# Decoder layer with latent attention, a state-space mixer and gated FFN

A Trainium2 kernel in Tile, and a series of changes to it. Each change is traced through the code, then its result is given.

The kernel runs one layer over 1024 tokens, with float32 operands split into a high float32r part and a low remainder so that three matmuls, as in `mm3`, form one product. In the final stage, rows of `g_d` meet `wdn` through seven products of blocks or their sums, `P1` to `P7`, over 11 pairs in two chunks. A Python loop walks `steps`: before step `k` it issues the sums booked in `before`, then the splits that `prepare_to(k)` brings forward, then the matmuls on TensorE. The tiles `X[i, p_]` with `i` from 1 to 4 have six slots per tag, and the last 18 splits are assigned by `places`, some of them to the slots of used-up `X` tiles. Tile derives the waits between engines from what each instruction reads and writes, and a slot passes on only after the last reader of its tile.

## The inputs

The reference program's inputs, by name, type and shape:

~~~text
x: float32 [1, 1024, 1024]
positions: int32 [1, 1024]
norm_mix_pre: float32 [1, 1024]
norm_mix_post: float32 [1, 1024]
norm_ffn_pre: float32 [1, 1024]
norm_ffn_post: float32 [1, 1024]
w_in: float32 [1, 1024, 2212]
mla_q_norm: float32 [1, 256]
mla_w_q_up: float32 [1, 256, 768]
mla_kv_norm: float32 [1, 128]
mla_w_kv_up: float32 [1, 128, 1024]
sc_conv_w: float32 [1, 3, 256]
ssd_conv_w: float32 [1, 4, 768]
ssd_conv_b: float32 [1, 768]
ssd_dt_bias: float32 [1, 4]
ssd_a_log: float32 [1, 4]
ssd_d: float32 [1, 4]
ssd_norm: float32 [1, 256]
w_out: float32 [1, 1024, 1024]
ffn_w_up: float32 [1, 1024, 5632]
ffn_conv_w: float32 [1, 3, 5632]
ffn_conv_b: float32 [1, 5632]
ffn_w_down: float32 [1, 2816, 1024]
~~~

## The kernel

This version passes the check below. Parts that the changes do not touch are left out, as marked.

~~~python
import math
from contextlib import ExitStack
import concourse.bass as bass
import concourse.tile as tile
from concourse import mybir
from concourse._compat import with_exitstack
F32 = mybir.dt.float32
F32R = mybir.dt.float32r
BF16 = mybir.dt.bfloat16
I32 = mybir.dt.int32
AF = mybir.ActivationFunctionType
ALU = mybir.AluOpType
PSUM = bass.MemoryType.PSUM
DRAM = bass.MemoryType.DRAM
D = 1024
T = 1024
H = 8
NOPE = 64
ROPE = 32
QK = NOPE + ROPE
VD = 64
FFN = 2816
EPS = 1e-6
SCALE = QK ** -0.5
NEG = -1e30
KD = D // 128
NT = T // 128
NJ = FFN // 128
NQ = 420
_COLS = {}
# ... lines 31 to 35 left out
NCP = _n
@with_exitstack
def trunk(ctx: ExitStack, tc: tile.TileContext, x, xt, pos, cp, cst, amask, gains, wqkv, win, wqn, wqr, wkn,
# ... lines 39 to 41 left out
    def newpool(stack, name, bufs=1, **kw):
        if kw.get("space") is not DRAM:
            kw.setdefault("reuse_waits", "tile")
        return stack.enter_context(tc.tile_pool(name=name, bufs=bufs, **kw))
# ... lines 46 to 49 left out
    cpt = const.tile([128, NCP], F32, name="cpt")
    ct = const.tile([128, 384], F32, name="ct")
    post = const.tile([128, NT], I32, name="post")
# ... lines 53 to 56 left out
    ones = const.tile([128, 2], F32, name="ones")
    dve.memset(ones, 1.0)
    def par(name, i=0, w=1):
        c = _COLS[name] + i
        return cpt[:, c:c + w]
    def load_raw(src, w=1024):
        if more and more[2] % 3 == 2:
            raw = more[0].tile([128, 1024], F32, name="xraw")
        else:
            raw = wst.tile([128, 1024], F32, name="raw", bufs=2)
        if more:
            more[2] += 1
        sp.dma_start(out=raw[:, 0:w], in_=src)
        return raw
    more = []
    def split_w(raw, w=1024, eng=None):
        if more and more[1] % 4 == 3:
            hi = more[0].tile([128, 1024], F32R, name="xhi")
            lo = more[0].tile([128, 1024], F32R, name="xlo")
        else:
            hi = wst.tile([128, 1024], F32R, name="whi", bufs=3)
            lo = wst.tile([128, 1024], F32R, name="wlo", bufs=3)
        if more:
            more[1] += 1
        act.copy(hi[:, 0:w], raw[:, 0:w])
        (eng or pool).tensor_tensor(out=lo[:, 0:w], in0=raw[:, 0:w], in1=hi[:, 0:w].bitcast(F32), op=ALU.subtract)
        return hi, lo
    def load_w(src, w=1024):
        return split_w(load_raw(src, w), w)
    def mm3(ps, ah, al, bh, bl, start, stop):
        pe.matmul(ps, ah, bh, start=start, stop=False)
        pe.matmul(ps, ah, bl, start=False, stop=False)
        return pe.matmul(ps, al, bh, start=False, stop=stop)
    def rsqrt(sp_, v, n, tag, bufs=2):
        y = sp_.tile([128, n], F32, name=tag + "_y", bufs=bufs)
        t = sp_.tile([128, n], F32, name=tag + "_t", bufs=bufs)
# ... lines 93 to 102 left out
    def rsqrt_act(sp_, v, n, tag, bufs=2):
        y = sp_.tile([128, n], F32, name=tag + "_y", bufs=bufs)
        t = sp_.tile([128, n], F32, name=tag + "_t", bufs=bufs)
        act.activation(t, v, AF.Sqrt)
        dve.reciprocal(out=y, in_=t)
        dve.tensor_tensor(out=t, in0=y, in1=y, op=ALU.mult)
        dve.scalar_tensor_tensor(out=t, in0=t, scalar=-0.5, in1=v, op0=ALU.mult, op1=ALU.mult)
        dve.scalar_tensor_tensor(out=y, in0=t, scalar=1.5, in1=y, op0=ALU.add, op1=ALU.mult)
        return y
# ... lines 112 to 115 left out
    for i in range(4, 8):
        y[i] = yA.tile([128, T], F32, name=f"y{i}")
    acts = ExitStack()
    keep = newpool(acts, "keep")
    qkvT = [keep.tile([128, 2, T], F32R, name="a8", bufs=3) for _ in range(3)]
# ... lines 121 to 123 left out
    def bank(tag="sk"):
        return psA.tile([128, 512], F32, name=tag)
    ah = newpool(a, "ah", side="right")
    hh = ah.tile([128, KD, T], F32R, name="hh")
    hl = ah.tile([128, KD, T], F32R, name="hl")
    al = newpool(a, "al")
    rB = al.tile([128, T], F32, name="rB")
    cq_ss = al.tile([128, 2 * NT], F32, name="cq_ss")
    x_ss = al.tile([128, NT], F32, name="x_ss")
    crs = ExitStack()
    crp = newpool(crs, "crp")
    craw = crp.tile([128, NT, NQ], F32, name="craw")
    rope_d = dram.tile([32, T], F32, name="rope_d")
    krope_d = dram.tile([32, 2, T], F32, name="krope_d")
    qrope_d = dram.tile([2, 128, 2, T], F32, name="qrope_d")
    def mean_square(t):
        xk = st1.tile([128, D], F32, name="xk", bufs=4)
        junk = st1.tile([128, D], BF16, name="junk", bufs=1)
        sp.dma_start(out=xk, in_=x[t * 128:(t + 1) * 128, :])
        act.activation(junk, xk, AF.Square, accum_out=x_ss[:, t:t + 1])
    def angles():
        pf = al.tile([128, NT], F32, name="pf")
        dve.tensor_copy(pf, post)
        ang = al.tile([128, NT, 16], F32, name="ang")
# ... lines 148 to 150 left out
        nn = al.tile([128, NT, 16], F32, name="nn")
# ... lines 152 to 160 left out
        sc = al.tile([128, NT, 32], F32, name="sc")
        hs = al.tile([128, NT, 16], F32, name="hs")
# ... lines 163 to 167 left out
    with ExitStack() as g0:
# ... lines 169 to 171 left out
        zero = st.tile([128, 420], F32R, name="zero", bufs=1)
# ... lines 173 to 175 left out
        for k in range(KD):
            wr = st.tile([128, NQ], F32, name="wr", bufs=2)
            wh = st.tile([128, NQ], F32R, name="wh", bufs=2)
            wl = st.tile([128, NQ], F32R, name="wl", bufs=2)
            xr = st.tile([128, T], F32, name="xr", bufs=2)
# ... lines 181 to 208 left out
    if True:
        ms = small.tile([128, NT], F32, name="ms")
        dve.tensor_scalar(out=ms, in0=x_ss, scalar1=1.0 / D, scalar2=EPS, op0=ALU.mult, op1=ALU.add)
        rx = rsqrt(small, ms, NT, "rs")
    def col_to_rows(col, n, stack_pool, dst, tag):
        pt = bank()
        pe.transpose(pt[0:n, 0:128], col, ident)
        sb = stack_pool.tile([n, 128], F32, name="c_sb")
        dr = dram.tile([n, 128], F32, name=tag + "_dr")
        dve.tensor_copy(sb, pt[0:n, 0:128])
        sp.dma_start(out=dr, in_=sb)
        sp.dma_start(out=dst, in_=dr.rearrange("a b -> (a b)").partition_broadcast(dst.shape[0]))
    col_to_rows(rx, NT, small, rB, "rx")
    with ExitStack() as g2:
        st = newpool(g2, "st2")
        tb = st.tile([32, T], F32, name="tb")
# ... lines 225 to 230 left out
        jk = st.tile([128, 256], BF16, name="jk")
# ... lines 232 to 235 left out
        v2 = st.tile([128, 2, NT], F32, name="v2")
        r2 = st.tile([128, NT], F32, name="r2")
# ... lines 238 to 264 left out
        kr = st.tile([128, NT, 32], F32, name="kr")
        ko = st.tile([128, NT, 32], F32, name="ko")
        kt = st.tile([128, NT, 16], F32, name="kt")
# ... lines 268 to 274 left out
        ks = st.tile([32, 2, T], F32R, name="ks")
# ... lines 276 to 283 left out
        dtv = al.tile([128, NT, 4], F32, name="dtv")
# ... lines 285 to 289 left out
    xbc = [xp.tile([128, 2, T], F32, name=f"xbc{i}") for i in range(3)]
    marks = []
    def in_tile(src, after=None):
# ... lines 293 to 300 left out
        u = ut.tile([128, T], F32, name="u")
# ... lines 302 to 305 left out
    def taps(dst, u, wname, i, width):
        for s in range(1, width):
            dve.scalar_tensor_tensor(out=dst[:, s:T], in0=u[:, 0:T - s], scalar=par(wname, i * width + width - 1 - s),
                                     in1=dst[:, s:T], op0=ALU.mult, op1=ALU.add)
    dve.tensor_tensor(out=dtv, in0=dtv, in1=par("dtb", 0, 4).unsqueeze(1).broadcast_to([128, NT, 4]), op=ALU.add)
    dtf = dtv.rearrange("p c h -> p (c h)")
    e = al.tile([128, 32], F32, name="e")
    s_ = al.tile([128, 32], F32, name="s_")
    s2 = al.tile([128, 32], F32, name="s2")
    po = al.tile([128, 32], F32, name="po")
# ... lines 316 to 327 left out
    av = al.tile([128, 4], F32, name="av")
    act.activation(av, par("alog", 0, 4), AF.Exp)
    adt = al.tile([128, NT, 4], F32, name="adt")
# ... lines 331 to 335 left out
    acs = al.tile([128, 32], F32, name="acs")
# ... lines 337 to 339 left out
    acr = al.tile([32, 128], F32, name="acr")
    dve.tensor_copy(acr, pa2[0:32, 0:128])
    acs_d = dram.tile([NT, 4, 128], F32, name="acs_d")
    sp.dma_start(out=acs_d.rearrange("c h l -> (c h) l"), in_=acr)
    for i in range(6):
        u = in_tile(win[i], last_sq if i == 2 else None)
        if i == 1:
            tc.add_manual_dep(first_tr.ins, marks[2].ins.name,
                              mybir.DependencyInfo(mybir.DependencyClass.NoSync, mybir.DependencyReason.DATA),
                              reason="the norms of c_q and c_kv take that long")
        acc = ut.tile([128, T], F32, name="acc", bufs=1)
# ... lines 351 to 356 left out
    with ExitStack() as g4:
        st = newpool(g4, "st4")
        tb = [st.tile([128, T], F32, name=f"tb{i}") for i in range(2)]
# ... lines 360 to 366 left out
        for hf in range(2):
# ... lines 368 to 373 left out
            for j in range(2):
                t1 = st.tile([128, 512], F32, name="t1", bufs=2)
                t2 = st.tile([128, 512], F32, name="t2", bufs=1)
                qr = st.tile([128, 2, 512], F32R, name="qr", bufs=2)
# ... lines 378 to 388 left out
    vs = sd.tile([128, NT], F32, name="vs")
    for c in range(NT):
        cs = slice(c * 128, (c + 1) * 128)
        aB = sd.tile([128, 4, 128], F32, name="aB", bufs=2)
        sp.dma_start(out=aB, in_=acs_d[c].rearrange("h l -> (h l)").partition_broadcast(128))
        eB = sd.tile([128, 4, 128], F32, name="eB")
        act.activation(eB, aB, AF.Exp)
        dg = sd.tile([128, 4, 128], F32, name="dg", bufs=2)
# ... lines 397 to 405 left out
        xd = sd.tile([128, 4, 64], F32, name="xd", bufs=2)
        dve.tensor_tensor(out=xd, in0=px[:, 0:256].rearrange("p (h q) -> p h q", h=4),
                          in1=dtv[:, c, :].unsqueeze(2).broadcast_to([128, 4, 64]), op=ALU.mult)
        if c < NT - 1:
            bt = sd.tile([128, 256], F32, name="bt")
            act.copy(bt, px[:, 256:512])
            xe = sd.tile([128, 4, 64], F32, name="xe")
# ... lines 413 to 416 left out
        M = dg
# ... lines 418 to 421 left out
        if c > 0:
            Cd = sd.tile([128, 4, 128], F32, name="Cd")
# ... lines 424 to 432 left out
        if c < NT - 1:
# ... lines 434 to 437 left out
            new = sd.tile([128, 4, 64], F32, name="prev", bufs=2)
# ... lines 439 to 449 left out
        sq = sd.tile([128, 2, 128], F32, name="sq")
# ... lines 451 to 456 left out
    col_to_rows(rs, NT, small, rB2 := sd.tile([128, T], F32, name="rB2"), "r2")
# ... lines 458 to 461 left out
    for i in range(2):
# ... lines 463 to 465 left out
        acc = ut.tile([128, T], F32, name="acc", bufs=1)
# ... lines 467 to 472 left out
    for i in range(4):
        y[i] = yB.tile([128, T], F32, name=f"y{i}")
    b = ExitStack()
    psb = newpool(b, "psb", bufs=2, space=PSUM)
    def sbank(tag):
        return psb.tile([128, 512], F32, name=tag, bufs={"po": 1, "pt": 3, "S": 4}[tag])
    vp = newpool(b, "vp")
    bk = newpool(b, "bk")
    Kt = [bk.tile([QK + 32 * i, 2, T], F32R, name=f"K{i}") for i in range(2)]
    Qt = [bk.tile([QK + 32 * i, 2, T], F32R, name=f"Q{i}") for i in range(2)]
# ... lines 483 to 485 left out
    mstrip = bk.tile([128, T], F32, name="mstrip")
# ... lines 487 to 489 left out
    pdz = [[bk.tile([128, 512], F32R, name=f"pd{i}{j}") for j in range(2)] for i in range(2)]
# ... lines 491 to 493 left out
    lsum = bk.tile([128, H, NT], F32, name="lsum")
    wvb = [bk.tile([128, 512], F32R, name=f"wv{i}") for i in range(2)]
# ... lines 496 to 498 left out
    def values(q, V, g):
        t = 2 * g
        pv = sbank("pt")
        for u in range(2):
            ts = slice((t + u) * 128, (t + u + 1) * 128)
            ds = slice(q * 256, (q + 1) * 256)
            mm3(pv[:, u * 256:(u + 1) * 256], kvT[:, 0, ts], kvT[:, 1, ts], wvb[0][:, ds], wvb[1][:, ds], True,
                True)
        pvv = pv.rearrange("p (u h d) -> p u h d", u=2, h=4)
        act.copy(V[:, t:t + 2, :, 0:64], pvv)
        dve.tensor_tensor(out=V[:, t:t + 2, :, 64:128], in0=pvv, in1=V[:, t:t + 2, :, 0:64].bitcast(F32),
                          op=ALU.subtract)
# ... lines 511 to 515 left out
    stage = {}
    def first_rows(K, hf, src):
        ts = slice(hf * 512, (hf + 1) * 512)
        act.copy(K[0:64, 0, ts], src[0:64, :])
        return dve.tensor_tensor(out=K[0:64, 1, ts], in0=src[0:64, :], in1=K[0:64, 0, ts].bitcast(F32),
                                 op=ALU.subtract)
    def project(pr):
        cs = slice(pr * 128, (pr + 1) * 128)
        kst = wk_.tile([128, T], F32, name="kst")
        qst = wk_.tile([128, T], F32, name="qst")
# ... lines 526 to 549 left out
    def prepare(h):
# ... lines 551 to 553 left out
        K, Q = Kt[eo], Qt[eo]
# ... lines 555 to 563 left out
    def a8(own):
        return own.tile([128, 4, 512], F32R, name="a8", bufs=3 if own is keep else 11)
    ysp = {}
    def split_y(tp, kh, own):
        ts = slice(tp * 256, (tp + 1) * 256)
        w_ = ysp[tp, kh] = a8(own)
        for k in range(4):
            act.copy(w_[:, k, 0:256], y[4 * kh + k][:, ts])
            dve.tensor_tensor(out=w_[:, k, 256:512], in0=y[4 * kh + k][:, ts], in1=w_[:, k, 0:256].bitcast(F32),
                              op=ALU.subtract)
    def scores(h, g):
        K, Q = Kt[h % 2], Qt[h % 2]
        P = []
        wide = g > 1
        m = wk_.tile([128, 2 + 2 * wide], F32, name=f"m{wide}", bufs=4)
        for jj in range(2):
# ... lines 580 to 582 left out
            p = wk_.tile([128, T], F32, name="P", bufs=7)
            first = n if n <= 512 else min(512, n - 256)
            for c, (c0, e_) in enumerate(((0, first), (first, n - first))[:1 + wide]):
                S = sbank("S")
# ... lines 587 to 600 left out
    def transposed(P, g, kk):
# ... lines 602 to 610 left out
        else:
            pth = wk_.tile([128, 512], F32R, name="pth", bufs=2)
            ptl = wk_.tile([128, 512], F32R, name="ptl", bufs=2)
# ... lines 614 to 623 left out
    def weighted(h, g, kk, V, pth, ptl, parts):
# ... lines 625 to 628 left out
        for z, (kb, c0) in enumerate(parts):
            pe.matmul(o, V[:, kb, h % 4, :], pth[:, c0:c0 + 256], start=kk == 0 and z == 0, stop=False)
            pe.matmul(o, V[:, kb, h % 4, :], ptl[:, c0:c0 + 256], start=False, stop=kk == g and z == 1)
        if last and kk == g:
            pr, eo = divmod(h, 2)
            G = g // 2
            tmp = wk_.tile([64, 512], F32, name="tmp")
            act.copy(tmp, po[0][64:128, :])
            dve.tensor_tensor(out=y[pr][eo * 64:eo * 64 + 64, G * 512:(G + 1) * 512], in0=po[0][0:64, :], in1=tmp,
                              op=ALU.add)
            if eo and G == (h < H - 1):
                normalise(pr)
    def normalise(pr):
        if pr == 3:
            raw = [load_raw(wout[k]) for k in (4, 5)]
            with tc.issue_after(prepared.ins):
                for k in (4, 5):
                    wk[k] = split_w(raw[k - 4])
            split_y(0, 1, keep)
            split_y(2, 1, keep)
        li = wk_.tile([128, 2 * NT], F32, name="li")
# ... lines 650 to 652 left out
        lr = wk_.tile([16, 128], F32, name="lr")
        dve.tensor_copy(lr, pt[0:16, 0:128])
        ld = dram.tile([2, T], F32, name="ld", bufs=2)
        rows_out[0] = sp.dma_start(out=ld.rearrange("a (j q) -> (a j) q", q=128), in_=lr)
        lB = wk_.tile([128, T], F32, name="lB")
        for eo in range(2):
            spread[0] = sp.dma_start(out=lB[eo * 64:(eo + 1) * 64, :], in_=ld[eo].partition_broadcast(64))
        dve.tensor_tensor(out=y[pr], in0=y[pr], in1=lB, op=ALU.mult)
    cnt = [0]
    rows_out = [None]
    po, last_exp, spread, last_score = [None], [None], [None], [None]
    wk = {}
    queue = []
    def drain(n):
        while len(queue) > n:
            weighted(*queue.pop(0))
    prepared = prepare(0)
    orders = (0, 1, 2, 3), (3, 2, 1, 0)
    steps = [(h, g) for h in range(H) for g in orders[h == H - 1]]
    ahead = [scores(*steps[i]) for i in range(1)]
    for i, (h, g) in enumerate(steps):
        if i % 4 == 0:
            if h % 4 == 0:
                drain(0)
                V = vp.tile([128, NT, 4, 128], F32R, name="V")
                for g_ in range(3):
                    values(h // 4, V, g_)
                with tc.issue_after(last_score[0].ins):
                    for g_ in range(3, 4):
                        values(h // 4, V, g_)
            if h + 1 < H:
                prepared = prepare(h + 1)
        if i + 1 < len(steps):
            ahead.append(scores(*steps[i + 1]))
        P = ahead.pop(0)
        for kk in range(g + 1):
# ... lines 689 to 695 left out
    psc = newpool(cpool, "psc", space=PSUM)
    def cbank():
        return psc.tile([128, 512], F32, name="cb", bufs=6)
    x2_st = {}
    cw = ExitStack()
    split_y(1, 1, ac)
    split_y(3, 1, ac)
    with tc.issue_after(rows_out[0].ins), tc.issue_after(last_exp[0].ins):
        wk[6] = load_w(wout[6])
    with tc.issue_after(spread[0].ins):
        wk[7] = load_w(wout[7])
    for tp in (0, 2, 1, 3):
# ... lines 708 to 713 left out
    gpost = cgp.tile([128, D], F32, name="gpost")
    sp.dma_start(out=gpost, in_=gains[0].partition_broadcast(128))
    cwk = newpool(cw, "cwk")
    gpre = cwk.tile([128, D], F32, name="gpre")
    sp.dma_start(out=gpre, in_=gains[1].partition_broadcast(128))
    ops = {"11": [a8(ac), a8(ac)], "21": [a8(ac), a8(ac)]}
    hrow = [None] * NT
    H0, H1 = slice(0, 512), slice(512, 1024)
    def put(nm, src, t):
        if nm not in ops:
            own = {"T2": (keep, keep), "22": (keep, ac)}.get(nm, (ac, ac))
            ops[nm] = [a8(o_) for o_ in own]
        ts = slice((t % 4) * 128, (t % 4 + 1) * 128)
        pt = psc.tile([128, 512], F32, name="tp", bufs=2)
        for q in range(4):
            pe.transpose(pt[:, q * 128:(q + 1) * 128], src[:, q * 128:(q + 1) * 128], ident)
        hA, hB = ops[nm]
        ptv = pt.rearrange("p (k t) -> p k t", k=4)
        act.copy(hA[:, :, ts], ptv)
        dve.tensor_tensor(out=hB[:, :, ts], in0=ptv, in1=hA[:, :, ts].bitcast(F32), op=ALU.subtract)
    def sum_put(nm, t, eng, late=False):
# ... lines 735 to 738 left out
        if nm == "T1":
            dst, a_, b_ = h1[:, H0], h1[:, H0], h0[:, H0]
        elif nm == "T2":
            dst, a_, b_ = h1[:, H0], h1[:, H1], h1[:, H0]
        elif nm == "T3":
            dst, a_, b_ = h0[:, H0], h1[:, H0], h0[:, H0]
        else:
            dst = cwk.tile([128, 512], F32, name="t4", bufs=2) if t < 6 else h0[:, H1]
# ... lines 747 to 752 left out
    def out_weights(g):
        r = {k: wk[k] for k in korder[g][:3 if g else 4]}
        for k in korder[g][len(r):]:
            r[k] = split_w(load_raw(wout[k]), eng=dve if k % 2 or not g else pool)
        wk.clear()
        wk.update(r)
        return r
    def out_products(g, grp, ws):
        po = [[cbank(), cbank()] for _ in grp]
        for ki, k in enumerate(korder[g]):
            wh, wl = ws[k]
            for i, t in enumerate(grp):
                w_ = ysp[t // 2, k // 4][:, k % 4, :]
                c0 = (t % 2) * 128
                for dh in range(2):
                    ds = slice(dh * 512, (dh + 1) * 512)
                    mm3(po[i][dh], w_[:, c0:c0 + 128], w_[:, 256 + c0:384 + c0], wh[:, ds], wl[:, ds], ki == 0, ki == 7)
        return po
    def load_x(grp):
        r = []
        for t in grp:
            for dh in range(2):
                xk = cxk.tile([128, 512], F32, name="xk", bufs=5)
                act.dma_start(out=xk, in_=x[t * 128:(t + 1) * 128, dh * 512:(dh + 1) * 512])
                r.append(xk)
        return r
    def norms(grp, po, xks):
        jk = cwk.tile([128, 512], BF16, name="jk2")
        n = len(grp)
        def mean(ss):
            v = cwk.tile([128, 3], F32, name="v1", bufs=2)
            dve.tensor_tensor(out=v[:, 0:n], in0=ss[:, 0:n, 0], in1=ss[:, 0:n, 1], op=ALU.add)
            dve.tensor_scalar(out=v[:, 0:n], in0=v[:, 0:n], scalar1=1.0 / D, scalar2=EPS, op0=ALU.mult, op1=ALU.add)
            return rsqrt_act(cwk, v[:, 0:n], n, f"rn{n}")
        ss1 = cwk.tile([128, 3, 2], F32, name="ss1", bufs=2)
        ss2 = cwk.tile([128, 3, 2], F32, name="ss2", bufs=2)
        for i, t in enumerate(grp):
            if t in (0, 4, 6, 7):
                m = cwk.tile([128, D], F32, name="mxa", bufs=2)
            elif t in (1, 5):
                m = cmr.tile([128, D], F32, name="mxb", bufs=2)
            else:
                m = cwk.tile([128, D], F32, name="mxc", bufs=2)
            hrow[t] = m
            for dh in range(2):
                ds = slice(dh * 512, (dh + 1) * 512)
                act.activation(jk, po[i][dh], AF.Square, accum_out=ss1[:, i, dh:dh + 1])
                dve.tensor_tensor(out=m[:, ds], in0=po[i][dh], in1=gpost[:, ds], op=ALU.mult)
        r1 = mean(ss1)
        for i, t in enumerate(grp):
            m = hrow[t]
            for dh in range(2):
                ds = slice(dh * 512, (dh + 1) * 512)
                dve.scalar_tensor_tensor(out=m[:, ds], in0=m[:, ds], scalar=r1[:, i:i + 1], in1=xks[2 * i + dh],
                                         op0=ALU.mult, op1=ALU.add)
                act.activation(jk, m[:, ds], AF.Square, accum_out=ss2[:, i, dh:dh + 1])
            x2_st[t] = act.dma_start(out=out[t * 128:(t + 1) * 128, :], in_=m)
        r2 = mean(ss2)
        for c_ in (H0, H1):
            for i, t in enumerate(grp):
# ... lines 813 to 815 left out
                if t < 4:
                    put("11" if c_ is H0 else "21", m, t)
    grps = ((0, 1, 4), (5, 2, 3), (6, 7))
    with tc.issue_after(spread[0].ins), tc.issue_after(last_exp[0].ins):
        ws = out_weights(0)
    po = out_products(0, grps[0], ws)
    xks = load_x(grps[0])
    ws = out_weights(1)
    norms(grps[0], po, xks)
    sum_put("T1", 4, pool)
    sum_put("T2", 4, pool)
    po = out_products(1, grps[1], ws)
    xks = load_x(grps[1])
    ws = out_weights(2)
    sum_put("22", 4, None)
    sum_put("T3", 4, pool)
    t4 = sum_put("T4", 4, pool, True)
    norms(grps[1], po, xks)
    sum_put("T1", 5, dve)
    sum_put("T2", 5, dve)
    sum_put("22", 5, None)
    sum_put("T3", 5, dve)
    t5 = sum_put("T4", 5, dve, True)
    po = out_products(2, grps[2], ws)
    xks = load_x(grps[2])
    g_d = dram.tile([NJ, 128, T], F32, name="g_d")
    NE = 3
    fr = ExitStack()
    def half(w, c):
        return [v_[:, c].rearrange("p (k c) -> p k c", k=4) for v_ in w]
    def first_weights(j, rg):
        ta = split_w(rg)
        return {"11": half(ta, H0), "12": half(ta, H1)}
# ... lines 849 to 853 left out
    def raws(j):
        ru = load_raw(wup[NJ + j])
        return load_raw(wup[j]), ru
    def wide_split():
        if more[1] % 4 == 3:
            r = more[0].tile([128, 1024], F32R, name="xhi"), more[0].tile([128, 1024], F32R, name="xlo")
        else:
            r = wst.tile([128, 1024], F32R, name="whi", bufs=3), wst.tile([128, 1024], F32R, name="wlo", bufs=3)
        more[1] += 1
        return r
    def half_split():
        return (ft.tile([128, 512], F32R, name="hh_", bufs=2), ft.tile([128, 512], F32R, name="hl_", bufs=2))
    def low(eng, lo, src, hi):
        eng.tensor_tensor(out=lo, in0=src, in1=hi.bitcast(F32), op=ALU.subtract)
    def ew(eng, dst, a_, b_, op):
        eng.tensor_tensor(out=dst, in0=a_, in1=b_, op=op)
    SUB, ADD = ALU.subtract, ALU.add
    def sab_weights(w, rg, ru, eng):
        ew(eng, ru[:, H0], ru[:, H0], ru[:, H1], ADD)
        ew(eng, ru[:, H1], ru[:, H0], rg[:, H0], SUB)
        tb = split_w(ru, eng=dve if w is wts[2] else pool)
        w.update({"S1": half(tb, H0), "S2": half(tb, H1)})
    def scd_weights(w, rg, ru):
        eng = dve if w is wts[2] else pool
        s1 = ft.tile([128, 512], F32, name="s1")
        ew(dve, s1, ru[:, H0], ru[:, H1], ADD)
        ew(dve, ru[:, H0], rg[:, H0], ru[:, H0], SUB)
        ew(dve, s1, s1, rg[:, H0], SUB)
        ew(dve, rg[:, H1], rg[:, H1], s1, SUB)
        d_ = half_split()
        act.copy(d_[0], rg[:, H1])
        low(eng, d_[1], rg[:, H1], d_[0])
        c_ = split_w(ru, eng=eng)
        w.update({"S3": half(c_, H0), "22": half(c_, H1), "S4": half(d_, H0)})
    def product(ps, a_, b_, w, start, c=slice(0, 512)):
        wh, wl = w[a_]
        hA, hB = ops[b_]
        for k in range(4):
            for i, (l_, r_) in enumerate(((wh, hA), (wh, hB), (wl, hA))):
                pe.matmul(ps[:, c], l_[:, k, :], r_[:, k, c], start=start and k == 0 and i == 0,
                          stop=k == 3 and i == 2, skip_group_check=not start or c.stop - c.start < 512)
    def conv(dst, i, u):
        act.activation(dst, u, AF.Identity, scale=par("fcw", i * 3 + 2), bias=par("fcb", i))
        taps(dst, u, "fcw", i, 3)
    def pair_first(j, w):
        ug = fu.tile([128, T], F32, name="ug", bufs=3)
        b_ = cbank()
        product(b_, "11", "11", w, True)
        act.copy(ug[:, H0], b_)
        a_ = cbank()
        product(a_, "12", "21", w, True)
        ew(dve, ug[:, H0], a_, ug[:, H0], ADD)
        return ug, b_
    def pair_s4(w, ug, b_, c_, uu):
        product(c_, "S4", "22", w, False)
        ew(dve, ug[:, H1], c_, ug[:, H1], ADD)
        product(b_, "S3", "T3", w, False)
        ew(dve, uu[:, H1], b_, uu[:, H1], ADD)
    def pair_end(j, w, ug, b_, c_, uu):
        product(b_, "22", "T4", w, False)
        act.copy(uu[:, H0], b_)
        gate(j, ug, uu, fa.tile([128, T], F32, name="cg", bufs=2), ft.tile([128, T], F32, name="cu"))
    def gate(j, ug, uu, cg, cu):
        conv(cg, j, ug)
        act.activation(cg, cg, AF.Silu)
        conv(cu, NJ + j, uu)
        gated(j, ug, uu, cg, cu)
    def gated(j, ug, uu, cg, cu):
        if j < NJ - 2:
            ew(dve, uu, cg, cu, ALU.mult)
            sp.dma_start(out=g_d[j], in_=uu)
        else:
            ew(dve, ug, cg, cu, ALU.mult)
            late_g.append((j, ug))
# ... lines 928 to 952 left out
    for j in range(NE):
        uu = ft.tile([128, T], F32, name="uu", bufs=3)
# ... lines 955 to 961 left out
    def identity(dst, i, u):
        act.activation(dst, u, AF.Identity, scale=par("fcw", i * 3 + 2), bias=par("fcb", i))
# ... lines 964 to 971 left out
    for j in range(NE - 1, NJ):
# ... lines 973 to 980 left out
        if more_:
            s1 = ft.tile([128, 512], F32, name="s1")
# ... lines 983 to 987 left out
        if prev:
            cu = ft.tile([128, T], F32, name="cu")
# ... lines 990 to 997 left out
        if final_:
            p.c = cbank()
            p.uu = fu.tile([128, T], F32, name="ug", bufs=3)
# ... lines 1001 to 1005 left out
        if j >= NE:
            if final_:
                ew(dve, p.uu[:, H1], p.b, p.uu[:, H1], ADD)
            product(p.c, "S4", "22", p.w, False)
            ew(dve, p.ug[:, H1], p.c, p.ug[:, H1], ADD)
        if more_:
            p.cg = fa.tile([128, T], F32, name="cg", bufs=2)
# ... lines 1013 to 1019 left out
            n.ug = fu.tile([128, T], F32, name="ug", bufs=3)
# ... lines 1021 to 1026 left out
            if j >= NE:
                ew(dve, p.uu[:, H1], p.b, p.uu[:, H1], ADD)
            ew(dve, rg[:, H1], rg[:, H1], rg[:, H0], SUB)
            low(dve, tc_[1], ru, tc_[0])
            act.copy(td[0], rg)
            low(dve, td[1], rg, td[0])
            if j < NJ - 2:
                n.c = cbank()
                n.uu = ft.tile([128, T], F32, name="uu", bufs=3)
                product(n.c, "S1", "T1", n.w, True)
                act.copy(n.uu[:, H1], n.c)
                a_ = psc.tile([128, 512], F32, name="tp", bufs=2)
# ... lines 1039 to 1046 left out
    cgs = [fa.tile([128, T], F32, name="cg", bufs=2) for _ in range(2)]
# ... lines 1048 to 1051 left out
    ds_ = ExitStack()
    xp = {3: newpool(ds_, "x3p", bufs=6)}
    dka = newpool(ds_, "dka", bufs=2)
    for i in (2, 1, 4):
        xp[i] = newpool(ds_, f"x{i}p", bufs=6)
    ab = newpool(ds_, "ab")
    dkb = newpool(ds_, "dkb")
    acc = [ab.tile([128, D], F32, name=f"acc{t}") for t in range(NT)]
    X = {}
    def load_x(i, p_):
        x_ = X[i, p_] = xp[i].tile([128, 1024], F32, name=f"x{i}")
        r_, c_ = 2 * p_ + (i in (2, 4)), H1 if i > 2 else H0
        sp.dma_start(out=x_[:, H0], in_=g_d[r_][:, c_])
        return sp.dma_start(out=x_[:, H1], in_=wdn[r_][:, H0 if i < 3 else H1])
    def store_late():
        j, g = late_g.pop(0)
        return sp.dma_start(out=g_d[j], in_=g)
    nsplit = 0
    def slot(where=None):
        nonlocal nsplit
        if isinstance(where, tuple):
            return [xp[i].tile([128, 1024], F32, name=f"x{i}").bitcast(F32R) for i in where]
        i = nsplit % 6 if where is None else where
        nsplit += where is None
        if i < 3:
            return wst.tile([128, 1024], F32R, name="whi", bufs=3), wst.tile([128, 1024], F32R, name="wlo", bufs=3)
        pl = dka if i < 5 else dkb
        return pl.tile([128, 1024], F32R, name="oh"), pl.tile([128, 1024], F32R, name="ol")
    def split(src, where=None):
        o = slot(where)
        act.copy(o[0], src)
        low(dve, o[1], src, o[0])
        return o
    O = {}
    def load_next(i, p_):
        if p_ in chunks[0]:
            load_x(i, p_ + n0)
            if p_ == chunks[0][-1] and p_ + 1 + n0 in chunks[1]:
                load_x(i, p_ + 1 + n0)
    def s1t1(p_):
        y_ = X["s", p_] = wst.tile([128, 1024], F32, name="raw", bufs=2)
        ew(dve, y_[:, H0], X[3, p_][:, H0], X[4, p_][:, H0], ADD)
        ew(dve, y_[:, H1], X[3, p_][:, H1], X[1, p_][:, H1], SUB)
    def s3t3(p_):
        ew(dve, X[3, p_][:, H0], X[1, p_][:, H0], X[3, p_][:, H0], SUB)
        ew(dve, X[3, p_][:, H1], X[4, p_][:, H1], X[3, p_][:, H1], SUB)
    def s2t2(p_):
        ew(dve, X[1, p_][:, H0], X[4, p_][:, H0], X[3, p_][:, H0], SUB)
        ew(dve, X[1, p_][:, H1], X[1, p_][:, H1], X[3, p_][:, H1], ADD)
    def s4t4(p_):
        ew(dve, X[2, p_], X[2, p_], X[1, p_], SUB)
        load_next(1, p_)
    SRC = {"P2": ((2, 0), (2, 0)), "P1": ((1, 0), (1, 0)), "P5": (("s", 1), ("s", 1)), "P6": ((1, 1), (1, 1)),
           "P7": ((3, 1), (3, 1)), "P3": ((2, 1), (4, 0)), "P4": ((4, 0), (2, 1))}
    SUMS = {"P5": s1t1, "P7": s3t3, "P6": s2t2, "P3": s4t4}
    def tok(ps, t, ol, or_, start, stop, more_):
        ts = slice(t * 128, (t + 1) * 128)
        for i, (l_, r_) in enumerate(((ol[0], or_[0]), (ol[0], or_[1]), (ol[1], or_[0]))):
            pe.matmul(ps[t], l_[:, ts], r_[:, H1], start=start and i == 0, stop=stop and i == 2,
                      skip_group_check=more_)
    chunks = (range(0, 5), range(5, 11))
    steps = []
    for ch in chunks:
        steps += [("c", "P2", p_) for p_ in ch]
        for p_ in ch:
            steps += [("b", "P1", p_), ("c", "P5", p_)]
        steps += [("b", "P6", p_) for p_ in ch]
        if ch is chunks[-1]:
            steps += [("c", "P3", p_) for p_ in ch]
        steps += [("b", "P7", p_) for p_ in ch]
        if ch is not chunks[-1]:
            for p_ in ch:
                steps += [("c", "P3", p_), ("b", "P4", p_)]
    at = {(q_, p_): k for k, (_, q_, p_) in enumerate(steps)}
    n0 = len(chunks[0])
    units = []
    for k, (_, q_, p_) in enumerate(steps):
        for s_ in SRC[q_]:
            u_ = s_ + (p_,)
            if u_ not in [v[0] for v in units]:
                units.append((u_, k))
    LEAD = 4
    before = {}
    def do(k, f, *a_):
        before.setdefault(max(k, 0), []).append((f, a_))
    for ci, ch in enumerate(chunks):
        k0 = at["P2", ch[0]]
        n = len(ch)
        for i, p_ in enumerate(ch):
            do(at["P1", p_] - LEAD + (-1 if ci else 1), s1t1, p_)
            do(k0 + n - LEAD + 2 + 13 * i // 5, s3t3, p_)
            do(k0 + n - LEAD + 2 + 13 * i // 5, s2t2, p_)
            do(at["P6", ch[0]] + i - 5 if ci else at["P7", ch[0]] + 2 * i - 1, s4t4, p_)
    for p_ in chunks[0]:
        load_x(2, p_)
    for p_ in chunks[0]:
        for i in (1, 3, 4):
            load_x(i, p_)
        if late_g:
            store_late()
    z_ = len(units) - 18
    places = dict(zip(range(z_, z_ + 18), ((1, 1), (1, 1), (1, 1), 0, 1, 2, (2, 4), (2, 4), (2, 4), (2, 4), (2, 4), 5,
                                           3, 4, (3, 3), 3, (3, 3), 4)))
    nu = 0
    fin = None
    def prepare_to(k):
        nonlocal nu
        while nu < len(units) and units[nu][1] <= k + (LEAD if nu < z_ else 6 if nu < z_ + 12 else 3):
            (i, v, p_), k_ = units[nu]
            O[i, v, p_] = split(X[i, p_], places.get(nu))
            nu += 1
            if (i, v) in ((2, 1), (3, 1), (4, 0)):
                load_next(i, p_)
    def gather(ps, t, row, c, copy):
        dst = acc[row + t][:, c]
        if copy:
            act.copy(dst, ps[t])
        else:
            ew(dve, dst, ps[t], dst, ADD)
    FULL = slice(0, 1024)
    def squares(t, c):
        jk = fin.tile([128, 512], BF16, name="fjk")
        act.activation(jk, acc[t][:, c], AF.Square, accum_out=ssd_[:, t, c is H1:(c is H1) + 1])
    def scales(t, n=1):
        v = fin.tile([128, 4], F32, name="fv", bufs=2)[:, 0:n]
        ew(dve, v, ssd_[:, t:t + n, 0], ssd_[:, t:t + n, 1], ADD)
        dve.tensor_scalar(out=v, in0=v, scalar1=1.0 / D, scalar2=EPS, op0=ALU.mult, op1=ALU.add)
        return rsqrt_act(fin, v, n, f"fr{n}")
    def finish(t, r, *cs):
        for c in cs:
            dve.scalar_tensor_tensor(out=acc[t][:, c], in0=acc[t][:, c], scalar=r, in1=gfin[:, c], op0=ALU.mult,
                                     op1=ALU.mult)
            st_ = pool.dma_start(out=out[t * 128:(t + 1) * 128, c], in_=acc[t][:, c], accum_op=ALU.add)
            tc.add_manual_dep(st_.ins, x2_st[t].ins.name,
                              mybir.DependencyInfo(mybir.DependencyClass.Sync, mybir.DependencyReason.DATA),
                              reason="the rows are added to what lies there")
    prepare_to(-2)
    act.copy(last[2][:, H0], b_last)
    cpool.close()
# ... lines 1191 to 1193 left out
    for k, (bk_, q_, p_) in enumerate(steps):
        ci = p_ >= n0
        ch = chunks[ci]
        for f, a_ in before.get(k, ()):
            f(*a_)
        prepare_to(k)
        first = (p_ == ch[0]) and q_ in ("P2", "P1", "P5")
        if first:
            pool_ = psb_ if bk_ == "b" else psc_
            bank[bk_] = [pool_.tile([128, 512], F32, name="p" + bk_) for _ in range(4)]
        ps = bank[bk_]
        stop = p_ == ch[-1]
        (i, v), (i2, v2) = SRC[q_]
        for t in range(4):
            tok(ps, t, O[i, v, p_], O[i2, v2, p_], first, stop, q_ not in ("P2", "P1", "P5"))
        if stop:
            for row, c in {"P2": ((0, H0),), "P1": ((0, H0),), "P6": ((0, H1),), "P5": ((4, H1),), "P7": ((4, H1),),
                           "P3": ((0, H1),), "P4": ((4, H0),)}[q_]:
                for t in range(4):
                    gather(ps, t, row, c, not ci and q_ in ("P2", "P6", "P5", "P4"))
        if not ci and q_ == "P7" and p_ == ch[0]:
            gate(*last, *cgs)
            store_late()
            fr.close()
            fin = newpool(ds_, "fin")
            gfin = fin.tile([128, D], F32, name="gfin")
            sp.dma_start(out=gfin, in_=gains[2].partition_broadcast(128))
            ssd_ = fin.tile([128, NT, 2], F32, name="ssd")
        if ci and q_ == "P6" and p_ == ch[0]:
            for t in range(4):
                squares(t, H0)
        if ci and q_ == "P7":
            i = p_ - ch[0]
            if i == 1:
                for t in range(4):
                    squares(t, H1)
            elif i == 2:
                r = scales(0, 4)
                finish(0, r[:, 0:1], FULL)
            elif 2 < i < 6:
                finish(i - 2, r[:, i - 2:i - 1], FULL)
    ps = bank["b"]
    for t in range(4):
        squares(4 + t, H1)
    for t in range(4):
        for p_ in ch:
            tok(ps, t, O[4, 0, p_], O[2, 1, p_], False, p_ == ch[-1], True)
        gather(ps, t, 4, H0, False)
        squares(4 + t, H0)
        r = scales(4 + t)
        finish(4 + t, r, *((FULL,) if t < 3 else (H1, H0)))
    by_hand.close()
    ds_.close()
_INS = ("x", "xt", "pos", "cp", "cst", "amask", "gains", "wqkv", "win", "wqn", "wqr", "wkn", "wv", "wout",
        "wup", "wdn")
def _layout(i):
    import numpy as np
    f = np.float32
    L = {}
# ... lines 1253 to 1256 left out
    cp = np.zeros((128, NCP), f)
    def put(name, arr, at=0):
        c = _COLS[name] + at
        cp[:, c:c + arr.shape[1]] = arr
    def cols(v):
        return np.asarray(v).reshape(-1, 128).T
# ... lines 1263 to 1276 left out
    r = np.arange(128)
    low = r[:, None] > r[None, :]
    L["cst"] = np.concatenate([np.eye(128, dtype=f), np.where(low, 0.0, 1.0).astype(f),
                               np.where(low, NEG, 0.0).astype(f)], axis=1)
    L["amask"] = np.concatenate([np.zeros((128, T - 128), f), np.where(low.T, NEG, 0.0).astype(f)], axis=1)
    L["gains"] = np.stack([np.asarray(i[k])[0] for k in ("norm_mix_post", "norm_ffn_pre", "norm_ffn_post")])
    w = np.asarray(i["w_in"])[0]
    L["wqkv"] = np.concatenate([w[:, 0:416], w[:, 2208:2212]], axis=1).reshape(KD, 128, NQ)
    def ctile(m):
        k = m.shape[0] // 128
        return m.reshape(k, 128, m.shape[1]).transpose(1, 0, 2).reshape(128, k * m.shape[1])
# ... lines 1288 to 1303 left out
def kernel(**inputs):
    import concourse.bacc as _bacc
    from concourse.bass_utils import run_bass_kernel_spmd as _run
    arrays = _layout(inputs)
    nc = _bacc.Bacc("TRN2", target_bir_lowering=False, num_devices=1)
    args = [nc.dram_tensor("in_" + k, v.shape, mybir.dt.from_np(v.dtype), kind="ExternalInput").ap()
            for k, v in arrays.items()]
    o = nc.dram_tensor("out_0", (T, D), F32, kind="ExternalOutput").ap()
    with tile.TileContext(nc) as tc:
        trunk(tc, *args, o)
    r = _run(nc, [{"in_" + k: v for k, v in arrays.items()}], core_ids=[0])
    return r.results[0]["out_0"].reshape(1, T, D)
~~~

## The check

Each version is built for the chip and then run in the instruction-level simulator with its race detector on. The run must end, and the outputs must be finite and agree with the reference within bounds. A version can fail by a data race (a PSUM bank conflict among them), a semaphore race, a deadlock, NaN or inf, wrong values, a read of memory that it has not written, or a refusal by the build. The simulator fills memory that was never written with NaN and refuses most reads of bytes that still belong to an earlier tile. Tile gives a tile its slot at its first write; tiles of one tag take their slots in the order in which the code first writes them, while other ready work may be reordered; a deadlock over slots is found when the kernel is built.

## Change 1, to the kernel above

~~~diff
--- before.py
+++ after.py
@@ -696,7 +696,6 @@
     psc = newpool(cpool, "psc", space=PSUM)
     def cbank():
         return psc.tile([128, 512], F32, name="cb", bufs=6)
-    x2_st = {}
     cw = ExitStack()
     split_y(1, 1, ac)
     split_y(3, 1, ac)
@@ -806,7 +805,7 @@
                 dve.scalar_tensor_tensor(out=m[:, ds], in0=m[:, ds], scalar=r1[:, i:i + 1], in1=xks[2 * i + dh],
                                          op0=ALU.mult, op1=ALU.add)
                 act.activation(jk, m[:, ds], AF.Square, accum_out=ss2[:, i, dh:dh + 1])
-            x2_st[t] = act.dma_start(out=out[t * 128:(t + 1) * 128, :], in_=m)
+            act.dma_start(out=out[t * 128:(t + 1) * 128, :], in_=m)
         r2 = mean(ss2)
         for c_ in (H0, H1):
             for i, t in enumerate(grp):
@@ -1181,10 +1180,7 @@
         for c in cs:
             dve.scalar_tensor_tensor(out=acc[t][:, c], in0=acc[t][:, c], scalar=r, in1=gfin[:, c], op0=ALU.mult,
                                      op1=ALU.mult)
-            st_ = pool.dma_start(out=out[t * 128:(t + 1) * 128, c], in_=acc[t][:, c], accum_op=ALU.add)
-            tc.add_manual_dep(st_.ins, x2_st[t].ins.name,
-                              mybir.DependencyInfo(mybir.DependencyClass.Sync, mybir.DependencyReason.DATA),
-                              reason="the rows are added to what lies there")
+            pool.dma_start(out=out[t * 128:(t + 1) * 128, c], in_=acc[t][:, c], accum_op=ALU.add)
     prepare_to(-2)
     act.copy(last[2][:, H0], b_last)
     cpool.close()
~~~

The explicit dependencies from the accumulating stores in `finish` to the earlier stores of the same rows of `out` are removed, along with the `x2_st` dictionary. Two things are to be checked: whether Tile itself makes each accumulating `pool.dma_start` wait until the `act.dma_start` to those rows of `out` has landed, and whether no remaining line needs `x2_st`.

`finish` issues nine accumulating stores: one for each of row blocks 0 to 6 and two halves for block 7. Each names rows `t * 128:(t + 1) * 128` of `out`, the rows that the `act.dma_start` in `norms` writes from `m`. The two go through different queues, which order nothing between them, and the Trainium skill's DMA page asks that an accumulating DMA wait for the earlier DMA's semaphore.

Both are traced accesses of one DRAM tensor, with the plain store first in the code. The accumulate reads and rewrites the stored bytes, so the pair is a read after write and a write after write. Tile makes the later instruction wait on the earlier one's completion for such an overlap; the removed call drew that same edge by hand. The nine accumulates cover disjoint rows or halves, so none meets another.

`x2_st` stood in three printed places: its creation, the assignment in `norms` and the lookup in `finish`. All three go together, and `st_` served only the removed call. The values added stay the same.

Verdict: it passes the check.

Result: the version passed the check.

## Change 2, on top of change 1

~~~diff
--- before.py
+++ after.py
@@ -696,6 +696,7 @@
     psc = newpool(cpool, "psc", space=PSUM)
     def cbank():
         return psc.tile([128, 512], F32, name="cb", bufs=6)
+    x2_d = dram.tile([T, D], F32, name="x2_d")
     cw = ExitStack()
     split_y(1, 1, ac)
     split_y(3, 1, ac)
@@ -805,7 +806,7 @@
                 dve.scalar_tensor_tensor(out=m[:, ds], in0=m[:, ds], scalar=r1[:, i:i + 1], in1=xks[2 * i + dh],
                                          op0=ALU.mult, op1=ALU.add)
                 act.activation(jk, m[:, ds], AF.Square, accum_out=ss2[:, i, dh:dh + 1])
-            act.dma_start(out=out[t * 128:(t + 1) * 128, :], in_=m)
+            act.dma_start(out=x2_d[t * 128:(t + 1) * 128, :], in_=m)
         r2 = mean(ss2)
         for c_ in (H0, H1):
             for i, t in enumerate(grp):
@@ -1114,11 +1115,10 @@
         steps += [("c", "P2", p_) for p_ in ch]
         for p_ in ch:
             steps += [("b", "P1", p_), ("c", "P5", p_)]
-        steps += [("b", "P6", p_) for p_ in ch]
+        steps += [("b", q_, p_) for q_ in ("P6", "P7") for p_ in ch]
         if ch is chunks[-1]:
             steps += [("c", "P3", p_) for p_ in ch]
-        steps += [("b", "P7", p_) for p_ in ch]
-        if ch is not chunks[-1]:
+        else:
             for p_ in ch:
                 steps += [("c", "P3", p_), ("b", "P4", p_)]
     at = {(q_, p_): k for k, (_, q_, p_) in enumerate(steps)}
@@ -1140,7 +1140,7 @@
             do(at["P1", p_] - LEAD + (-1 if ci else 1), s1t1, p_)
             do(k0 + n - LEAD + 2 + 13 * i // 5, s3t3, p_)
             do(k0 + n - LEAD + 2 + 13 * i // 5, s2t2, p_)
-            do(at["P6", ch[0]] + i - 5 if ci else at["P7", ch[0]] + 2 * i - 1, s4t4, p_)
+            do(at["P7", ch[0]] + (i - 5 if ci else 2 * i - 1), s4t4, p_)
     for p_ in chunks[0]:
         load_x(2, p_)
     for p_ in chunks[0]:
@@ -1148,16 +1148,18 @@
             load_x(i, p_)
         if late_g:
             store_late()
-    z_ = len(units) - 18
-    places = dict(zip(range(z_, z_ + 18), ((1, 1), (1, 1), (1, 1), 0, 1, 2, (2, 4), (2, 4), (2, 4), (2, 4), (2, 4), 5,
-                                           3, 4, (3, 3), 3, (3, 3), 4)))
     nu = 0
     fin = None
+    xk = {}
     def prepare_to(k):
         nonlocal nu
-        while nu < len(units) and units[nu][1] <= k + (LEAD if nu < z_ else 6 if nu < z_ + 12 else 3):
+        while nu < len(units) and units[nu][1] <= k + (LEAD if units[nu][1] < at["P3", chunks[-1][0]] else 7):
             (i, v, p_), k_ = units[nu]
-            O[i, v, p_] = split(X[i, p_], places.get(nu))
+            extra = None
+            if k_ >= at["P3", chunks[-1][0]]:
+                m = nu - (len(units) - 12)
+                extra = 1 if m < 3 else 3 if m < 6 else None
+            O[i, v, p_] = split(X[i, p_], extra)
             nu += 1
             if (i, v) in ((2, 1), (3, 1), (4, 0)):
                 load_next(i, p_)
@@ -1167,20 +1169,24 @@
             act.copy(dst, ps[t])
         else:
             ew(dve, dst, ps[t], dst, ADD)
-    FULL = slice(0, 1024)
     def squares(t, c):
         jk = fin.tile([128, 512], BF16, name="fjk")
         act.activation(jk, acc[t][:, c], AF.Square, accum_out=ssd_[:, t, c is H1:(c is H1) + 1])
+    def gained(t, c):
+        ew(dve, acc[t][:, c], acc[t][:, c], gfin[:, c], ALU.mult)
+    def load_x2(t):
+        xk[t] = fin.tile([128, D], F32, name="fx", bufs=3)
+        sp.dma_start(out=xk[t], in_=x2_d[t * 128:(t + 1) * 128, :])
     def scales(t, n=1):
         v = fin.tile([128, 4], F32, name="fv", bufs=2)[:, 0:n]
         ew(dve, v, ssd_[:, t:t + n, 0], ssd_[:, t:t + n, 1], ADD)
         dve.tensor_scalar(out=v, in0=v, scalar1=1.0 / D, scalar2=EPS, op0=ALU.mult, op1=ALU.add)
         return rsqrt_act(fin, v, n, f"fr{n}")
-    def finish(t, r, *cs):
+    def finish(t, r, cs):
         for c in cs:
-            dve.scalar_tensor_tensor(out=acc[t][:, c], in0=acc[t][:, c], scalar=r, in1=gfin[:, c], op0=ALU.mult,
-                                     op1=ALU.mult)
-            pool.dma_start(out=out[t * 128:(t + 1) * 128, c], in_=acc[t][:, c], accum_op=ALU.add)
+            dve.scalar_tensor_tensor(out=acc[t][:, c], in0=acc[t][:, c], scalar=r, in1=xk[t][:, c], op0=ALU.mult,
+                                     op1=ALU.add)
+            (act if c is H0 else sp).dma_start(out=out[t * 128:(t + 1) * 128, c], in_=acc[t][:, c])
     prepare_to(-2)
     act.copy(last[2][:, H0], b_last)
     cpool.close()
@@ -1215,29 +1221,43 @@
             gfin = fin.tile([128, D], F32, name="gfin")
             sp.dma_start(out=gfin, in_=gains[2].partition_broadcast(128))
             ssd_ = fin.tile([128, NT, 2], F32, name="ssd")
-        if ci and q_ == "P6" and p_ == ch[0]:
-            for t in range(4):
-                squares(t, H0)
-        if ci and q_ == "P7":
-            i = p_ - ch[0]
-            if i == 1:
+        if ci:
+            n = len(ch)
+            if q_ == "P6" and p_ == ch[0]:
                 for t in range(4):
-                    squares(t, H1)
-            elif i == 2:
-                r = scales(0, 4)
-                finish(0, r[:, 0:1], FULL)
-            elif 2 < i < 6:
-                finish(i - 2, r[:, i - 2:i - 1], FULL)
+                    squares(t, H0)
+            if q_ == "P6" and p_ in ch[1:5]:
+                gained(p_ - ch[1], H0)
+            if q_ == "P3" and p_ == ch[0]:
+                for t in range(4):
+                    squares(4 + t, H1)
+                for t in range(3):
+                    load_x2(t)
+            if q_ == "P3" and p_ in ch[1:5]:
+                gained(4 + p_ - ch[1], H1)
     ps = bank["b"]
     for t in range(4):
-        squares(4 + t, H1)
+        squares(t, H1)
+    ch = chunks[-1]
     for t in range(4):
         for p_ in ch:
             tok(ps, t, O[4, 0, p_], O[2, 1, p_], False, p_ == ch[-1], True)
+        if t == 0:
+            r = scales(0, 4)
+            for u in range(4):
+                gained(u, H1)
+                finish(u, r[:, u:u + 1], (H0, H1))
+                if u < 1:
+                    load_x2(3)
+            for u in (4, 5):
+                load_x2(u)
         gather(ps, t, 4, H0, False)
         squares(4 + t, H0)
+        gained(4 + t, H0)
         r = scales(4 + t)
-        finish(4 + t, r, *((FULL,) if t < 3 else (H1, H0)))
+        finish(4 + t, r, (H1, H0))
+        if t < 2:
+            load_x2(6 + t)
     by_hand.close()
     ds_.close()
 _INS = ("x", "xt", "pos", "cp", "cst", "amask", "gains", "wqkv", "win", "wqn", "wqr", "wkn", "wv", "wout",
~~~

The residual goes through `x2_d` and is added on chip, the last chunk runs `P7` before `P3`, and split slots and tail are reworked. Two things are to be checked: whether the slots chosen through `extra` can hold all operands that the closing `tok` loop reads until their last use, and whether `s4t4(p_)` precedes the `P3` split of `X[2, p_]`.

`extra` is handed to the unchanged `slot(where=None)`, which takes an integer as an index: 1 selects `whi` and `wlo`, 3 selects `dka`. The last 12 units are 65 to 76. Units 65 to 67 fill the three `whi` slots; 68 to 70, holding `O[4, 0, 6]`, `O[2, 1, 7]` and `O[4, 0, 7]`, all go to `dka`, whose tag `oh` has two slots.

The closing loop reads every one of these up to `t` = 3, so units 68 and 69 keep both slots until then. Unit 70's `act.copy(o[0], src)` waits for a third. Here the matmuls run in program order, and before that loop TensorE must pass `P3` for pair 7, which reads the unwritten `O[4, 0, 7]`. The circle closes and the build deadlocks. Units 72 to 76 would ask for occupied `whi` and `dka` slots too, but stand later.

`P7` now starts at step 59 and `P3` at 65, so `s4t4` is issued at 54 to 59. The `(2, 1)` splits follow unit 64, which comes at 60. That place holds; the slots decide.

Verdict: it deadlocks.

Result: the version deadlocked.

~~~text
DeadlockException: Deadlock detected!
Tile oh_9475 (needed by I-9477, InstTensorCopy from kernel.py::1082) is waiting for a slot of tag 'oh' (without tag= or offset=, a tile's tag is its name) of pool 'dka' (bufs=2); all of that tag's slots are held by oh_9467, oh_9471.
If the tiles on a line above must be live at the same time, raise bufs= for their tag or give some of them another tag.
  line 1328, in kernel: with tile.TileContext(nc) as tc:
~~~

## Change 3, on top of change 1

~~~diff
--- before.py
+++ after.py
@@ -1140,7 +1140,7 @@
             do(at["P1", p_] - LEAD + (-1 if ci else 1), s1t1, p_)
             do(k0 + n - LEAD + 2 + 13 * i // 5, s3t3, p_)
             do(k0 + n - LEAD + 2 + 13 * i // 5, s2t2, p_)
-            do(at["P6", ch[0]] + i - 5 if ci else at["P7", ch[0]] + 2 * i - 1, s4t4, p_)
+            do(at["P7", ch[0]] + (i - 5 if ci else 2 * i - 1), s4t4, p_)
     for p_ in chunks[0]:
         load_x(2, p_)
     for p_ in chunks[0]:
~~~

The second chunk's `s4t4` calls are anchored to the first `P7` step rather than the first `P6` step, with the offset `i - 5` kept. Two things are to be checked: whether no `x1` slot is handed to a split in `places` while `s4t4` still has to read `X[1, p_]`, and whether the `(2, 1)` split for `P3` reads `X[2, p_]` after `s4t4` has rewritten it.

Units 59, 60 and 61 are `(2, 1, 5)`, `(4, 0, 5)` and `(2, 1, 6)`, and `places` gives each the entry `(1, 1)`. They need six `x1` tiles, and `x1p` has six slots, filled by `X[1, 5]` to `X[1, 10]`. With a lead of 6 they are issued by `prepare_to(54)`, directly after the last `P6` unit. The first `P7` step is 65, so `s4t4(5)` to `s4t4(10)`, which still read those six tiles, come only before steps 60 to 65.

The `(2, 1)` splits are issued at steps 54 to 58, each ahead of the `s4t4` that rewrites `X[2, p_]`. That would give `P3` values not yet updated, but it also turns the slot wait into a circle. `s4t4(5)` may not overwrite `X[2, 5]` until unit 59's `act.copy(o[0], src)` has read it. That copy has no slot until some `X[1, p_]` is released. The remaining five calls follow later `(2, 1)` copies, which `manual_schedule` keeps behind this one on ScalarE. Six slots, six owners and no release: the build deadlocks, before wrong values can arise.

Verdict: it deadlocks.

Result: the version deadlocked.

~~~text
DeadlockException: Deadlock detected!
Tile x1_9344 (needed by I-9346, InstTensorCopy from kernel.py::1081) is waiting for a slot of tag 'x1' (without tag= or offset=, a tile's tag is its name) of pool 'x1p' (bufs=6); all of that tag's slots are held by x1_8606, x1_8672, x1_8714, x1_8760, x1_8802, x1_8805.
If the tiles on a line above must be live at the same time, raise bufs= for their tag or give some of them another tag.
  line 1308, in kernel: with tile.TileContext(nc) as tc:
~~~

## Change 4, on top of change 1

~~~diff
--- before.py
+++ after.py
@@ -1140,7 +1140,7 @@
             do(at["P1", p_] - LEAD + (-1 if ci else 1), s1t1, p_)
             do(k0 + n - LEAD + 2 + 13 * i // 5, s3t3, p_)
             do(k0 + n - LEAD + 2 + 13 * i // 5, s2t2, p_)
-            do(at["P6", ch[0]] + i - 5 if ci else at["P7", ch[0]] + 2 * i - 1, s4t4, p_)
+            do(at["P6", ch[0]] + i - 3 if ci else at["P7", ch[0]] + 2 * i - 1, s4t4, p_)
     for p_ in chunks[0]:
         load_x(2, p_)
     for p_ in chunks[0]:
~~~

Each `s4t4` call of the second chunk is placed two steps later, at `i - 3` from the first `P6` step instead of `i - 5`. Two things are to be checked: whether `s4t4(p_)` still comes before the `(2, 1)` split of `X[2, p_]` for `P3`, and whether splits placed at `(1, 1)` can take `x1` slots without deadlock or loss of an `X[1, p_]` that `s4t4` reads.

`P6` of the second chunk starts at step 53, so `s4t4(5)` to `s4t4(10)` are issued before steps 50 to 55. The last `P6` unit waits for `prepare_to(54)`, and the `(2, 1)` units for pairs 5 to 10 then come at steps 54, 54, 55, 56, 57 and 58. Each follows its own `s4t4`, so the order on `X[2, p_]` holds.

`prepare_to(54)` also asks for six `x1` tiles through the three `(1, 1)` entries. By then `s4t4` has been issued for pairs 5 to 9, so five slots come free: four for units 59 and 60, one for `o[0]` of unit 61. Its `o[1]`, first written by `low` on VectorE, needs the slot of `X[1, 10]`. The last reader there is `s4t4(10)`, issued at step 55 behind that `low` on VectorE, whose written order `manual_schedule` fixes here. Each waits for the other.

ScalarE then stops too: unit 65 takes the `x2` slot of `X[2, 5]`, but unit 66 needs that of `X[2, 6]`, which the stuck `low` still reads. The build deadlocks.

Verdict: it deadlocks.

Result: the version deadlocked.

~~~text
DeadlockException: Deadlock detected!
Tile x1_9358 (needed by I-9360, InstTensorTensor from kernel.py::866) is waiting for a slot of tag 'x1' (without tag= or offset=, a tile's tag is its name) of pool 'x1p' (bufs=6); all of that tag's slots are held by x1_8805, x1_9349, x1_9350, x1_9353, x1_9354, x1_9357.
Tile x2_9402 (needed by I-9404, InstTensorCopy from kernel.py::1081) is waiting for a slot of tag 'x2' (without tag= or offset=, a tile's tag is its name) of pool 'x2p' (bufs=6); all of that tag's slots are held by x2_8721, x2_8767, x2_8812, x2_8850, x2_8853, x2_9398.
If the tiles on a line above must be live at the same time, raise bufs= for their tag or give some of them another tag.
  line 1308, in kernel: with tile.TileContext(nc) as tc:
~~~
